# A change to a kernel

A Trainium2 kernel in raw Bass. Each change is traced through the code before it is run; then its result is given, and at the end why.

## The inputs

From the reference program:

~~~python
D_MODEL = 1024
BATCH = 1
SEQ = 256
DEPTH = 4
N_MIXERS = 3
N_MEM = 256
GRID_W = 64
HEAD_DIM = 64
ROPE_THETA = 10000.0
LN_EPS = 1e-5
RMS_EPS = 1e-6
MASK_VALUE = -1e30
FNET_GROUPS = 4
GQA_Q_HEADS = D_MODEL // HEAD_DIM
GQA_KV_HEADS = GQA_Q_HEADS // 4
Q_BLOCK = 128
DIL_PAIRS = ((128, 1), (512, 4), (2048, 16))
DIL_GROUPS = len(DIL_PAIRS)
DIL_HEADS = D_MODEL // HEAD_DIM
DIL_WIDTH = DIL_GROUPS * DIL_HEADS * HEAD_DIM
MEM_HEADS = 4
MEM_WIDTH = MEM_HEADS * HEAD_DIM
BRANCH_WIDTH = D_MODEL
INNER = BRANCH_WIDTH + MEM_WIDTH
TAIL = INNER + MEM_WIDTH
COLS_A = TAIL
COLS_B = GQA_Q_HEADS * HEAD_DIM + 2 * GQA_KV_HEADS * HEAD_DIM + TAIL
COLS_C = 3 * DIL_WIDTH + TAIL
N_LAYERS_A = (DEPTH + 2) // 3
N_LAYERS_B = (DEPTH + 1) // 3
N_LAYERS_C = DEPTH // 3
DEEPNORM_ALPHA = (2.0 * DEPTH) ** 0.25
DEEPNORM_BETA = (8.0 * DEPTH) ** -0.25
DEPTH_2 = 2
CHUNK = 128
D_MIX = D_MODEL
GMLP_HEADS = 4
GMLP_HEAD_DIM = 64
GMLP_W = GMLP_HEADS * GMLP_HEAD_DIM
SSD_HEADS = 6
def setup_inputs(seed=0):
    out = dict(first_inputs(seed))
    for name, value in second_inputs(seed + 1).items():
        if name != "x":
            out[name + "_2"] = value
    return out
def setup_inputs(seed=0):
    import zlib
    import numpy as np
    out = dict(_drawn_inputs(seed))
    spreads = {}
    factors = {'mem': 2.999,
     'w_mem_kv': 2.778,
     'q_norm_g': 8.0,
     'k_norm_g': 8.0,
     'gmlp_v_norm_g_2': 21.351,
     'gmlp_b_s_2': 8.0,
     'ssd_conv_b_2': 2.865,
     'ssd_norm_g_2': 4.023,
     'mla_q_norm_g_2': 8.0,
     'mla_kv_norm_g_2': 8.0,
     'final_norm_g_2': 22.465,
     'norm_mlp_g_2': 2.864}
    for name, (base, spread) in spreads.items():
        noise = np.random.default_rng([zlib.crc32(name.encode()), seed]).standard_normal(out[name].shape)
        drawn = base * np.exp(spread * noise) if base else spread * noise
        out[name] = __import__('jax').numpy.asarray(drawn.astype(out[name].dtype))
    for name, factor in factors.items():
        out[name] = (out[name] * factor).astype(out[name].dtype)
    return out
~~~

## The kernel

This version passes the check below. Parts that the changes do not touch are left out, as marked.

~~~python
from contextlib import ExitStack
import numpy as np
import concourse.bass as bass
from concourse import mybir
F32 = mybir.dt.float32
F32R = mybir.dt.float32r
I32 = mybir.dt.int32
ACT = mybir.ActivationFunctionType
ALU = mybir.AluOpType
AX = mybir.AxisListType
P = 128
S = 256
NB = S // P
D = 1024
KT = D // P
# ... lines 16 to 18 left out
BIG = 3.0e38
# ... lines 20 to 25 left out
PROBS = 4
# ... lines 27 to 29 left out
GW = D // 4
DIL_W = 3 * D
# ... lines 32 to 46 left out
HALF = GW // 2 + 1
RAW_SLOTS = 3
SPLIT_SLOTS = 3
# ... lines 50 to 101 left out
def build(nc, A, out):
    _, n_kept = constants()
    with ExitStack() as ctx:
# ... lines 105 to 109 left out
        h_hi = sb("h_hi", [P, KT, S], F32R)
        h_lo = sb("h_lo", [P, KT, S], F32R)
# ... lines 112 to 114 left out
        dft_hi = sb("dft_hi", [P, 2, 2 * HALF], F32R)
        dft_lo = sb("dft_lo", [P, 2, 2 * HALF], F32R)
# ... lines 117 to 121 left out
        N_COL_A, N_COL_B = 80, 106
        col_a = sb("col_a", [P, N_COL_A])
        col_b = sb("col_b", [P, N_COL_B])
# ... lines 125 to 128 left out
        split_t = sb("split_t", [P, 2, 512])
# ... lines 130 to 132 left out
        bank = [ctx.enter_context(nc.psum_tensor(f"bank{i}", [P, 512], F32)) for i in range(8)]
# ... lines 134 to 136 left out
        ident = K("ident")
        class Steps:
            def __init__(self, name):
                self.sem = ctx.enter_context(nc.semaphore(name))
                self.order, self.made, self.unit = {}, 0, {}
                every.append(self)
            def at(self, key):
                return self.order.setdefault(key, len(self.order) + 1)
            def after(self, key):
                return self.sem, self.at(key)
            def next(self, key):
                self.made += 1
                assert self.at(key) == self.made, (key, self.at(key), self.made)
                self.unit[key] = len(units) - 1
                return 1
        every = []
        product_done = Steps("product_done")
# ... lines 154 to 159 stand in the diff
        w_rounded = Steps("w_rounded")
        w_split = Steps("w_split")
        tables_rounded = Steps("tables_rounded")
        tables_split = Steps("tables_split")
        a_exp = Steps("a_exp")
        row_stats = Steps("row_stats")
# ... lines 166 to 168 left out
        rows_normal = Steps("rows_normal")
        rows_normal_v = Steps("rows_normal_v")
        h_rounded = Steps("h_rounded")
        h_ready = Steps("h_ready")
# ... lines 173 to 181 left out
        rope_read = Steps("rope_read")
        values_read = Steps("values_read")
        tokens_read = Steps("tokens_read")
        spectrum_read = Steps("spectrum_read")
# ... lines 186 to 216 left out
        unit_done = {}
        open_unit = {}
        down_done = {}
        left = {}
# ... lines 221 to 233 left out
        rows_b = arena[0:N_COL_B, 7428:7428 + P]
# ... lines 235 to 275 left out
        def S_(at, n):
            return stat[:, at:at + n]
# ... lines 278 to 282 left out
        def ln_cols(i):
            if i == 0:
                return col_a[:, 0:8], col_a[:, 8:16]
            return col_a[:, 16 + 8 * (i - 1):24 + 8 * (i - 1)], col_a[:, 48 + 8 * (i - 1):56 + 8 * (i - 1)]
        col_at, n_b = {}, 0
# ... lines 288 to 300 left out
        def rows_of(w, k0, kts, c0, n):
            return w[k0:k0 + kts * P, c0:c0 + n].rearrange("(k p) n -> p k n", p=P), kts, n
        LAYERS = [("a", 0), ("b", 0), ("c", 0), ("a", 1)]
        LAYER_NAMES = [f"{k}{j}" for k, j in LAYERS] + [("d0", "mix")]
        BY_SCALAR = [(0, 0), (0, 1), (1, 1)]
        C_SECTIONS = [("qk", 0), ("v", 0), ("qk", 1), ("gates",), ("qk", 2), ("v", 1), ("qk", 3)]
        C_EARLY_GATES = (4, 0, 1, "qm")
        C_PAIRS = [("d", 0, b) for b in range(NB)] + [("d", 1, b) for b in range(NB)] + [("d", 2, b) for b in range(NB)] + [("d", 3, b) for b in range(NB)]
# ... lines 309 to 316 left out
        C_BANK = {}
# ... lines 318 to 329 left out
        def attention_order(n, lags=LONG, steps="stv"):
            lag = dict(zip("stv", (0, *lags)))
            for i in range(n + lags[-1]):
                for what in steps:
                    if 0 <= i - lag[what] < n:
                        yield what, i - lag[what]
        A_GATE_BANK, A_SPECTRUM_BANK = (2, 5, 1, 2, 7), (0, 4, 6, 7)
        B_PAIRS = [("m", p) for p in range(2)] + [("h", p) for p in range(8)]
        B_OUT_BANK, B_TURN_BANK = 7, (3, 6)
        B_CHUNK_BANK = ((2, 3), (0, 2), (0, 1))
        def b_out_key(L, q):
            if q % 2 == 0:
# ... lines 342 to 346 left out
        def _(pe):
            def unit(source):
                u = len(units)
                units.append(source)
                pe.wait_ge(w_split.sem, w_split.at(u))
                slot, (_, kts, n) = u % SPLIT_SLOTS, source
                return u, [w[:, slot, 0:kts * n].rearrange("p (k n) -> p k n", k=kts) for w in (w_hi, w_lo)]
            def mm3(o, lhs, rhs, start, stop):
                nc.tensor.matmul(o, lhs[0], rhs[0], start=start, stop=False)
                nc.tensor.matmul(o, lhs[0], rhs[1], start=False, stop=False)
                return nc.tensor.matmul(o, lhs[1], rhs[0], start=False, stop=stop)
            def hT(k, b=None):
                cols = slice(0, S) if b is None else slice(b * P, (b + 1) * P)
                return h_hi[:, k, cols], h_lo[:, k, cols]
            def rT(k, b=None):
                cols = slice(0, S) if b is None else slice(b * P, (b + 1) * P)
# ... lines 363 to 375 left out
            def feature_major(key, b, source, act, reader=act_read, hidden=None):
# ... lines 377 to 383 left out
                step = kts if hidden is None else 2
# ... lines 385 to 393 left out
            def token_major(keys, banks, sources, act, reader=act_read, hidden=None, opened=True, closed=True):
# ... lines 395 to 400 left out
                for s, source in enumerate(sources):
                    u, w = unit(source)
                    _, kts, n = source
                    step = kts if hidden is None else 2
                    for k2, b in [(k2, b) for k2 in range(0, kts, step) for b in range(NB)]:
# ... lines 406 to 413 left out
                        if last_unit and closed:
                            i.then_inc(product_done.sem, product_done.next(keys[b]))
                        elif b == NB - 1:
                            i.then_inc(product_done.sem, product_done.next(("unit", u)))
# ... lines 418 to 427 left out
            def hidden_from_rows(L, b0):
                for b in range(NB):
                    for j in range(4):
                        if b == 0:
                            pe.wait_ge(rows_normal.sem, rows_normal.at((L, 0, j // 2)))
                            if b0 + j in left:
                                pe.wait_ge(*left[b0 + j])
                            left[b0 + j] = tiles_read.after((L, "zt", j))
                        elif j < 2:
                            pe.wait_ge(rows_normal_v.sem, rows_normal_v.at(L))
                        else:
                            pe.wait_ge(rows_normal.sem, rows_normal.at((L, 1, 1)))
                        for m in range(2):
                            k = 2 * j + m
# ... lines 442 to 447 stand in the diff
                        pe.wait_ge(*left[4 + j])
                    left[4 + j] = tiles_read.after((L, "zt", j))
                    for b in range(NB):
                        pe.wait_ge(dve_read.sem, dve_read.at((*added, n, b)))
                        for m in range(2):
                            k = 2 * j + m
                            i = nc.tensor.transpose(bank[4 + j][:, m * S + b * P:m * S + (b + 1) * P], x[:, b, k * P:(k + 1) * P], ident)
                    i.then_inc(product_done.sem, product_done.next((L, "zt", j)))
# ... lines 456 to 466 left out
            def out_unit(L, i, n, k0, kts, bs=range(NB)):
# ... lines 468 to 470 left out
                for b in bs:
# ... lines 472 to 477 left out
                    elif b == NB - 1:
                        m.then_inc(product_done.sem, product_done.next(("unit", u)))
# ... lines 480 to 487 left out
            nc.tensor.transpose(bank[0][:, 0:N_COL_A], rows_a, ident[0:N_COL_A, 0:N_COL_A])\
                .then_inc(product_done.sem, product_done.next(("cols", "a")))
# ... lines 490 to 496 left out
            left[5] = act_read.after(("mem", "v"))
            o = bank[5]
            for b in range(NB):
                for k in range(KT):
                    i = mm3(o[:, b * MEM_W:(b + 1) * MEM_W], rT(k, b), [a[:, k, :] for a in w], k == 0, k == KT - 1)
            i.then_inc(product_done.sem, product_done.next(("mem", "v")))
            unit_done[u] = ("mem", "v")
            for li, (kind, j) in enumerate(LAYERS):
# ... lines 505 to 514 stand in the diff
                    def spectrum():
# ... lines 516 to 532 stand in the diff
                        pe.wait_ge(dve_read.sem, dve_read.at((L, "f1", t, 1)))
                        n_b = A_SPECTRUM_BANK[t]
                        if n_b in left:
                            pe.wait_ge(*left[n_b])
                        left[n_b] = out_read.after((L, "f2", t))
                        o = bank[n_b]
# ... lines 539 to 603 left out
                    out_unit(L, li, 1, 8, 2)
                    out_unit(L, li, 1, 0, 4)
                    out_unit(L, li, 0, 4, 4)
                    out_unit(L, li, 1, 4, 4)
                elif kind == "b":
                    w = A["w_in_b"][0]
# ... lines 610 to 630 stand in the diff
                            for b in range(NB):
                                pe.wait_ge(roped.sem, roped.at((L, "q", t0 // 2, b)))
                            transposes((L, "qt", t), B_TURN_BANK[t % 2],
                                       [qkv[:, b, m * P:(m + 1) * P] for m in (2 * t, 2 * t + 1) for b in range(NB)], act_read)
# ... lines 635 to 685 left out
                            pair_turned(q - 2)
                        if q < len(B_PAIRS):
                            pair_scores(q)
# ... lines 689 to 697 stand in the diff
                    turn_k()
                    heads(1)
                    half_chunk(1, 1)
# ... lines 701 to 728 left out
                    out_unit(L, li, 1, 8, 2, (0,))
                    residual(L, 1, (1,))
                    out_unit(L, li, 1, 8, 2, (1,))
                    out_unit(L, li, 1, 0, 4)
                    out_unit(L, li, 0, 4, 4)
# ... lines 734 to 759 stand in the diff
                        banks = [C_BANK["v", vh, g, b] for b in range(NB)]
                        u, (hi, lo) = unit(rows_of(w, kh * 512, 4, 2 * DIL_W + g * D + vh * 512, 512))
                        for b in range(NB):
                            if kh == 0:
                                if banks[b] in left:
                                    pe.wait_ge(*left[banks[b]])
                                left[banks[b]] = values_read.after((L, "v", vh, g, b))
# ... lines 767 to 770 left out
                            elif b == 1:
                                m.then_inc(product_done.sem, product_done.next(("unit", u)))
# ... lines 773 to 805 left out
                    def pair_turned(q):
                        for par in range(2):
                            pe.wait_ge(probs_scaled.sem, probs_scaled.at((L, q, par)))
                            pr = c_slot(q, par)
                            cols = [b * S + k * P for k in range(2) for b in range(NB)] if C_PAIRS[q][0] == "m" else [k * P for k in range(4)]
# ... lines 811 to 902 left out
                    out_unit(L, li, 1, 8, 2, (0,))
                    out_unit(L, li, 1, 0, 4, (0,))
                    pair_values(q + 3)
                    residual(L, 1, (1,))
                    out_unit(L, li, 1, 8, 2, (1,))
# ... lines 908 to 914 stand in the diff
                for b in range(NB):
                    n_b = 2 * b + n
                    if j % 2 == 0:
                        if n_b in left:
                            pe.wait_ge(*left[n_b])
                        left[n_b] = act_read.after(("x", b, n))
# ... lines 921 to 947 left out
                            i.then_inc(product_done.sem, product_done.next(("unit", u)))
# ... lines 949 to 1116 left out
                            i.then_inc(product_done.sem, product_done.next(("unit", u)))
# ... lines 1118 to 1251 left out
        def _(act):
            def round_unit(u):
                _, kts, n = units[u]
                act.wait_ge(w_loaded[u % RAW_SLOTS], 16 * sum(len(units[n][0].shape) - 2 for n in range(u % RAW_SLOTS, u + 1, RAW_SLOTS)))
                if u >= SPLIT_SLOTS:
                    act.wait_ge(product_done.sem, product_done.at(unit_done[u - SPLIT_SLOTS]))
                nc.scalar.activation(w_hi[:, u % SPLIT_SLOTS, 0:kts * n], w_raw[:, u % RAW_SLOTS, 0:kts * n], ACT.Copy).then_inc(w_rounded.sem, w_rounded.next(u))
# ... lines 1259 to 1261 left out
            def evac(key, dst, src, func=ACT.Copy, scale=1.0, bias=0.0, ahead=SPLIT_SLOTS):
                round_weights(key, ahead)
                act.wait_ge(product_done.sem, product_done.at(key))
                args = {} if func == ACT.Copy else {"bias": bias}
                nc.scalar.activation(dst, src, func, scale=scale, **args).then_inc(act_read.sem, act_read.next(key))
            def flat2(a):
                return a.rearrange("p a b -> p (a b)")
            def hidden_hi(L, nxt, tiles, tiles_there):
                for j in range(4):
# ... lines 1271 to 1276 stand in the diff
                nc.scalar.activation(flat2(r_hi[:, 2 * j:2 * j + 2, :]), bank[4 + j][:, :], ACT.Copy).then_inc(split_hi.sem, split_hi.next(("mem", j)))
            round_unit(1)
            evac(("cols", "a"), col_a[:], bank[0][:, 0:N_COL_A])
            act.wait_ge(x_loaded, 256)
            for b, n in BY_SCALAR:
                act.wait_ge(row_stats.sem, row_stats.at(("in", b)))
                nc.scalar.activation(z[:, b, n * 512:(n + 1) * 512], x_in[:, b, n * 512:(n + 1) * 512], ACT.Identity,
                                     scale=S_(8 + b, 1), bias=S_(10 + b, 1)).then_inc(rows_normal.sem, rows_normal.next(("in", b, n)))
            hidden_hi("in", "a0", split_t, tiles_read)
            act.wait_ge(ident_loaded, 16)
            act.wait_ge(consts_loaded, 32)
            nc.scalar.activation(flat2(dft_hi[:, :, :]), const_once, ACT.Copy)
            nc.scalar.activation(ident_r[:], ident, ACT.Copy).then_inc(tables_rounded.sem, tables_rounded.next(0))
            evac(("mem", "k"), flat2(mkT[:, :, :]), bank[4][:, :])
            evac(("mem", "v"), flat2(mv[:, :, :]), bank[5][:, :])
# ... lines 1292 to 1298 stand in the diff
                            round_weights((L, "f1", g, 0), 1)
                            act.wait_ge(product_done.sem, product_done.at((L, "f1", g, 0)))
                            o = bank[2 * (g % 3)][:, 0:2 * HALF].rearrange("p (s k) -> p s k", s=2)
                            nc.scalar.activation(spectra[:, 0, g, 0, :, :], o[:, :, 0:P], ACT.Copy)
                            nc.scalar.activation(spectra[:, 0, g, 1, :, :], o[:, :, P:0:-1], ACT.Copy).then_inc(spectrum_read.sem, spectrum_read.next((L, "f1", g, 0)))
                    def pair_exp(q):
                        round_weights((L, "s", q, 1), SPLIT_SLOTS - 1)
                        for par in range(2):
                            act.wait_ge(product_done.sem, product_done.at((L, "s", q, par)))
                            act.wait_ge(row_max.sem, row_max.at((L, q, par)))
                            for b in range(NB):
                                n = 4 * (q % 3) + 2 * par + b
                                ins = nc.scalar.activation(b_slot(q, par)[:, b * S:(b + 1) * S], bank[4 + par][:, b * S:(b + 1) * S], ACT.Exp,
                                                           bias=S_(256 + n, 1), accum_out=S_(268 + n, 1))
# ... lines 1313 to 1336 left out
                elif kind == "b":
# ... lines 1338 to 1350 left out
                    def heads(q):
# ... lines 1352 to 1357 left out
                        if q < len(B_PAIRS):
                            round_weights((L, "s", q, 1), SPLIT_SLOTS - 1)
                            for par in range(2):
# ... lines 1361 to 1364 left out
                                for b in range(NB):
                                    n = 4 * (q % 3) + 2 * par + b
                                    ins = nc.scalar.activation(b_slot(q, par)[:, b * S:(b + 1) * S], bank[4 + par][:, b * S:(b + 1) * S], ACT.Exp,
                                                               bias=S_(256 + n, 1), accum_out=S_(268 + n, 1))
# ... lines 1369 to 1405 left out
                else:
                    def pair_exp(q):
                        kind, _, _ = C_PAIRS[q]
                        round_weights((L, "s", q, 1), 0)
                        for par in range(2):
# ... lines 1411 to 1421 left out
                            else:
                                act.wait_ge(dve_read.sem, dve_read.at((L, "s", q, par)))
                                nc.scalar.activation(pr, pr, ACT.Exp, scale=-1.0,
                                                     bias=S_(16 + 4 * sl, 1), accum_out=S_(32 + 4 * sl, 1)).then_inc(exp_done.sem, exp_done.next((L, q, par)))
# ... lines 1426 to 1465 left out
                    def v_section(vh, turned, before):
                        for i in range(6):
                            heads("v", vh, i, turned=(turned, 2) if i == before else None)
                            if i % 2:
                                if (vh, i) == (1, 1):
                                    act.wait_ge(product_done.sem, product_done.at((L, "ao", 1)))
                                for b in range(NB):
# ... lines 1473 to 1475 left out
                                    nc.scalar.activation(cv[:, b, i // 2, :], bank[C_BANK["v", vh, i // 2, b]][:, :], ACT.Copy).then_inc(values_read.sem, values_read.next(key))
# ... lines 1477 to 1480 left out
                    for n, u in enumerate(C_EARLY_GATES):
                        heads("gates", n, turned=(1, 2) if n == 1 else None)
                        if u == "qm":
                            round_weights((L, "qm"), 1)
                            act.wait_ge(product_done.sem, product_done.at((L, "qm")))
                            nc.scalar.activation(flat2(c_qmT), bank[C_BANK["gates", n, 0]][:, :], ACT.Copy, scale=0.125).then_inc(gate_read.sem, gate_read.next((L, "qm")))
# ... lines 1487 to 1503 left out
                        if q == C_TAIL + 1:
                            gate_raw(3, 2)
                    pair_turned(C_TAIL + 3)
# ... lines 1507 to 1519 stand in the diff
                if square_sum.made:
                    act.wait_ge(square_sum.sem, square_sum.made)
                nc.scalar.activation(squares, a, ACT.Square, accum_out=total).then_inc(square_sum.sem, square_sum.next(key))
            def half_squares(L, key, b, n):
                cols = slice(n * 512, (n + 1) * 512)
                row_squares(z[:, b, cols], x[:, b, cols], S_(2 * b + n, 1), (L, key, b, n))
            for l in range(2):
# ... lines 1527 to 1536 left out
                else:
# ... lines 1538 to 1540 left out
                    for n in range(2):
                        for b in range(NB):
                            act.wait_ge(dve_read.sem, dve_read.at(("d0", "dn", n, b)))
# ... lines 1544 to 1549 left out
                def pair_exp(p):
                    for h in (2 * p, 2 * p + 1):
# ... lines 1552 to 1554 left out
                        for b, (c0, c1) in enumerate(((0, P), (P, P + S))):
# ... lines 1556 to 1559 left out
                            nc.scalar.activation(prob[:, h % PROBS, c0:c1], masked[:, h % 2, c0:c1], ACT.Exp, scale=-1.0,
                                                        bias=S_(16 + 4 * (h % PROBS) + b, 1), accum_out=S_(32 + 4 * (h % PROBS) + b, 1)).then_inc(exp_done.sem, exp_done.next((L, h, b)))
# ... lines 1562 to 1635 left out
                act.wait_ge(product_done.sem, product_done.at((L, "at")))
                nc.scalar.activation(flat2(r_hi[:, 0:2, :]), bank[GATING_BANK][:, :], ACT.Copy).then_inc(split_hi.sem, split_hi.next((L, "at")))
# ... lines 1638 to 1675 left out
        def _(dve):
# ... lines 1677 to 1684 left out
            def product(key, ahead=SPLIT_SLOTS - 1):
                weights(key, ahead)
                dve.wait_ge(product_done.sem, product_done.at(key))
# ... lines 1688 to 1696 left out
            MUL, ADD, SUB = ALU.mult, ALU.add, ALU.subtract
# ... lines 1698 to 1709 left out
            def split_hidden(L, nxt, b0, gain, shift, natural=False, js=range(4), next_gain=None):
                tiles = split_t if next_gain is None else masked
                for j in range(js[0], js[-1] + 2):
                    if j in js:
                        product((L, "zt", j))
                        if j >= 2:
                            dve.wait_ge(h_ready.sem, h_ready.at((nxt, j - 2)))
                        if next_gain is not None and j >= 2:
                            product(("xt", 0) if j == 2 else ("x", 1, 0))
                        t = split_t[:, j % 2, :]
                        for m in range(2):
                            k = 2 * j + m
                            src, dst = bank[b0 + j][:, m * S:(m + 1) * S], t[:, m * S:(m + 1) * S]
                            if natural:
                                src = src.rearrange("p (a b c) -> p a b c", a=4, b=4)
                                dst = dst.rearrange("p (c b a) -> p a b c", a=4, b=4)
                            if shift is None:
                                ins = v.tensor_scalar(dst, src, gain[:, k:k + 1], None, MUL)
                            else:
                                ins = v.tensor_scalar(dst, src, gain[:, k:k + 1], shift[:, k:k + 1], MUL, ADD)
                        ins.then_inc(tiles_read.sem, tiles_read.next((L, "zt", j)))
                        if next_gain is not None:
                            dve.wait_ge(tiles_read.sem, tiles_read.made)
                            for m in range(2):
                                half = slice(m * S, (m + 1) * S)
                                ins = v.tensor_scalar(masked[:, j % 2, half], t[:, half], next_gain[:, 2 * j + m:2 * j + m + 1], None, MUL)
                            ins.then_inc(tiles_gained.sem, tiles_gained.next((L, "zt", j)))
                    if j - 1 in js:
                        pair = slice(2 * j - 2, 2 * j)
                        there = tiles_read if next_gain is None else tiles_gained
                        dve.wait_ge(there.sem, there.at((L, "zt", j - 1)))
# ... lines 1741 to 1746 stand in the diff
                for three in (3.0, 12.0, 768.0):
                    stt(t, y, a, y, MUL, MUL)
                    if three < 768.0:
                        stt(y, t, three, y, SUB, MUL)
                return v.scalar_tensor_tensor(y, t, three, y, SUB, MUL)
            def row_norm(L, b, factor=1.0):
# ... lines 1753 to 1756 left out
                v.scalar_tensor_tensor(S_(10 + b, 1), mean, -1.0, S_(8 + b, 1), MUL, MUL).then_inc(row_stats.sem, row_stats.next((L, b)))
            def normal_half(L, src):
                v.tensor_scalar(z[:, 1, 0:512], src, S_(154, 1), S_(9, 1), SUB, MUL).then_inc(rows_normal_v.sem, rows_normal_v.next(L))
            def gated(L, j, key, src, parts=range(3), ahead=SPLIT_SLOTS - 1):
                t, pair = split_t[:, 0, :], slice(2 * j, 2 * j + 2)
                for part in parts:
                    if part == 0:
                        product(key, ahead)
                        v.scalar_tensor_tensor(t, src, 1.0 / ALPHA, flat2(gate[:, pair, :]), MUL, MUL).then_inc(out_read.sem, out_read.next(key))
                    elif part == 1:
                        dve.wait_ge(out_read.sem, out_read.at(key))
                        v.tensor_copy(flat2(r_hi[:, pair, :]), t).then_inc(gated_hi.sem, gated_hi.next((L, j)))
                    else:
                        dve.wait_ge(gated_hi.sem, gated_hi.at((L, j)))
                        v.tensor_tensor(flat2(r_lo[:, pair, :]), t, flat2(r_hi[:, pair, :]).bitcast(F32), SUB).then_inc(r_ready.sem, r_ready.next((L, j)))
                        dve.wait_ge(r_ready.sem, r_ready.made)
# ... lines 1773 to 1788 left out
            dve.wait_ge(act_read.sem, act_read.at(("cols", "a")))
            split_hidden("in", "a0", 0, *ln_cols(0))
# ... lines 1791 to 1793 left out
            v.tensor_tensor(flat2(dft_lo[:, :, :]), const_once, flat2(dft_hi[:, :, :]).bitcast(F32), SUB).then_inc(tables_split.sem, tables_split.next("lo"))
            for li, (kind, j) in enumerate(LAYERS):
                L = f"{kind}{j}"
                if kind == "a":
                    for g in range(4):
                        product((L, "f1", g, 1))
                        o = bank[2 * (g % 3) + 1][:, 0:2 * HALF].rearrange("p (s k) -> p s k", s=2)
                        v.tensor_copy(spectra[:, 1, g, 0, :, :], o[:, :, 0:P])
                        v.tensor_copy(spectra[:, 1, g, 1, :, :], o[:, :, P:0:-1]).then_inc(dve_read.sem, dve_read.next((L, "f1", g, 1)))
                    for q in range(2):
                        for par in range(2):
                            product((L, "s", q, par), 1)
                            v.tensor_reduce(S_(256 + 4 * q + 2 * par, 2), bank[4 + par][:, :].rearrange("p (b k) -> p b k", b=NB), AX.X, ALU.max, negate=True)\
# ... lines 1807 to 1816 left out
                    for of in (4, 0, 1, 2, 3):
                        key, n_b = ((L, "mo"), B_OUT_BANK) if of == 4 else ((L, "f2", of), A_SPECTRUM_BANK[of])
# ... lines 1819 to 2004 left out
                for n in range(2):
                    for b in range(NB):
                        product((L, "wo", n, b))
# ... lines 2008 to 2017 stand in the diff
                product(key)
                xx = x[:, b, n * 512:(n + 1) * 512]
                ins = v.tensor_tensor(xx, xx, o[:, :], ADD) if factor is None else v.scalar_tensor_tensor(xx, o[:, :], factor, xx, MUL, ADD)
                ins.then_inc(dve_read.sem, dve_read.next(key))
# ... lines 2022 to 2028 left out
            for l in range(2):
# ... lines 2030 to 2032 left out
                def latent(i, nm, a, c0, n):
# ... lines 2034 to 2039 left out
                    dve.wait_ge(latent_normal.sem, latent_normal.made)
                val, low, dt = S_(256, 12), S_(76, 12), S_(452, 12)
                def step_inputs():
# ... lines 2043 to 2046 left out
                    dve.wait_ge(steps_in.sem, steps_in.made)
# ... lines 2048 to 2339 left out
~~~

## The check

Each version is built for the chip and then run in the instruction-level simulator with its race detector on. The run must end, and the outputs must be finite and agree with the reference within bounds. A version can fail by a data race, a semaphore race, a deadlock, NaN or inf, wrong values, a read of memory that it has not written, or a refusal by the build. The simulator fills memory that was never written with NaN and refuses most reads of bytes that still belong to an earlier tile.

## Change 1, to the kernel above

~~~diff
--- before.py
+++ after.py
@@ -154,6 +154,7 @@
         act_read = Steps("act_read")
         dve_read = Steps("dve_read")
         tiles_read = Steps("tiles_read")
+        tiles_scaled = Steps("tiles_scaled")
         state_read = Steps("state_read")
         gating_read = Steps("gating_read")
         out_read = Steps("out_read")
@@ -442,6 +443,43 @@
                             i = nc.tensor.transpose(bank[b0 + j][:, m * S + b * P:m * S + (b + 1) * P], z[:, b, k * P:(k + 1) * P], ident)
                         if b == NB - 1:
                             i.then_inc(product_done.sem, product_done.next((L, "zt", j)))
+            def turn_rows(L, b):
+                for j in range(4):
+                    n_b = 4 + 2 * b + j // 2
+                    if b == 1 and j < 2:
+                        pe.wait_ge(rows_normal_v.sem, rows_normal_v.at(L))
+                    else:
+                        pe.wait_ge(rows_normal.sem, rows_normal.at((L, b, j // 2)))
+                    if j % 2 == 0:
+                        if n_b in left:
+                            pe.wait_ge(*left[n_b])
+                        (tiles_scaled if b == 0 else tiles_read).at((L, "zt", b, j))
+                        left[n_b] = (tiles_scaled if b == 0 else tiles_read).after((L, "zt", b, j + 1))
+                    for k in (2 * j, 2 * j + 1):
+                        i = nc.tensor.transpose(bank[n_b][:, k % 4 * P:(k % 4 + 1) * P], z[:, b, k * P:(k + 1) * P], ident)
+                    i.then_inc(product_done.sem, product_done.next((L, "zt", b, j)))
+            def chunk_by_halves(before, L, keys, banks, sources, reader):
+                opened = []
+                for b in range(NB):
+                    if banks[b] in left:
+                        pe.wait_ge(*left[banks[b]])
+                    left[banks[b]] = reader.after(keys[b])
+                    for kh in range(2):
+                        if b == 0:
+                            opened.append(unit(sources[kh]))
+                        u, (hi, lo) = opened[kh]
+                        for k in range(4):
+                            if k % 2 == 0:
+                                pe.wait_ge(h_ready.sem, h_ready.at((L, b, 2 * kh + k // 2)))
+                            m = mm3(bank[banks[b]][:, :], hT(4 * kh + k, b), (hi[:, k, :], lo[:, k, :]), kh + k == 0, kh == 1 and k == 3)
+                        if kh == 1:
+                            m.then_inc(product_done.sem, product_done.next(keys[b]))
+                            unit_done[u] = keys[b]
+                        elif b == 1:
+                            m.then_inc(product_done.sem, product_done.next(("unit", u)))
+                            unit_done[u] = ("unit", u)
+                        else:
+                            turn_rows(before, 1)
             def stream_tiles(L, added, n):
                 for j in (2 * n, 2 * n + 1):
                     if 4 + j in left:
@@ -505,10 +543,10 @@
                 L = f"{kind}{j}"
                 if li == 1:
                     pe.wait_ge(rows_b_loaded, 16 * ROW_B_DMAS)
-                    if 3 in left:
-                        pe.wait_ge(*left[3])
-                    left[3] = act_read.after(("cols", "b"))
-                    nc.tensor.transpose(bank[3][:, 0:N_COL_B], rows_b, ident[0:N_COL_B, 0:N_COL_B])\
+                    if 2 in left:
+                        pe.wait_ge(*left[2])
+                    left[2] = act_read.after(("cols", "b"))
+                    nc.tensor.transpose(bank[2][:, 0:N_COL_B], rows_b, ident[0:N_COL_B, 0:N_COL_B])\
                         .then_inc(product_done.sem, product_done.next(("cols", "b")))
                 if kind == "a":
                     w = A["w_in_a"][j]
@@ -516,17 +554,18 @@
                         if j == 0:
                             pe.wait_ge(consts_loaded, 32)
                             pe.wait_ge(tables_split.sem, tables_split.at("lo"))
-                        for g in range(4):
-                            for b in range(NB):
-                                n_b = 2 * (g % 3) + b
-                                if n_b in left:
-                                    pe.wait_ge(*left[n_b])
-                                left[n_b] = (spectrum_read if b == 0 else dve_read).after((L, "f1", g, b))
-                                if j == 1 and b == 0:
-                                    pe.wait_ge(h_ready.sem, h_ready.at((L, g)))
-                                for k in range(2):
-                                    i = mm3(bank[n_b][:, 0:2 * HALF], hT(2 * g + k, b), (dft_hi[:, k, :], dft_lo[:, k, :]), k == 0, k == 1)
-                                i.then_inc(product_done.sem, product_done.next((L, "f1", g, b)))
+                        for g, b in [(g, b) for g in range(4) for b in range(NB)] if j == 0 else [(g, b) for b in range(NB) for g in range(4)]:
+                            n_b = 2 * (g % 3) + b
+                            if n_b in left:
+                                pe.wait_ge(*left[n_b])
+                            left[n_b] = (spectrum_read if b == 0 else dve_read).after((L, "f1", g, b))
+                            if j == 1:
+                                pe.wait_ge(h_ready.sem, h_ready.at((L, b, g)))
+                            for k in range(2):
+                                i = mm3(bank[n_b][:, 0:2 * HALF], hT(2 * g + k, b), (dft_hi[:, k, :], dft_lo[:, k, :]), k == 0, k == 1)
+                            i.then_inc(product_done.sem, product_done.next((L, "f1", g, b)))
+                            if (j, b, g) == (1, 0, 1):
+                                turn_rows(LAYER_NAMES[li - 1], 1)
                     def tokens(t):
                         dt = K("dft_tok").rearrange("p (b s c) -> p b s c", b=NB, s=3)
                         pe.wait_ge(spectrum_read.sem, spectrum_read.at((L, "f1", t, 0)))
@@ -610,21 +649,17 @@
                     def half_chunk(c, kh):
                         banks = B_CHUNK_BANK[c]
                         u, (hi, lo) = unit(rows_of(w, kh * 512, 4, c * 512, 512))
-                        step = 2 if c == 2 else 4
-                        for k2 in range(0, 4, step):
-                            if c == 2:
-                                pe.wait_ge(h_ready.sem, h_ready.at((L, 2 * kh + k2 // 2)))
-                            for b in range(NB):
-                                if kh + k2 == 0:
-                                    if banks[b] in left:
-                                        pe.wait_ge(*left[banks[b]])
-                                    left[banks[b]] = tokens_read.after((L, "p", c, b))
-                                for k in range(k2, k2 + step):
-                                    m = mm3(bank[banks[b]][:, :], hT(4 * kh + k, b), (hi[:, k, :], lo[:, k, :]), kh + k == 0, kh == 1 and k == 3)
-                                if kh == 1 and k2 + step == 4:
-                                    m.then_inc(product_done.sem, product_done.next((L, "p", c, b)))
-                                elif k2 + step == 4 and b == 1:
-                                    m.then_inc(product_done.sem, product_done.next(("unit", u)))
+                        for b in range(NB):
+                            if kh == 0:
+                                if banks[b] in left:
+                                    pe.wait_ge(*left[banks[b]])
+                                left[banks[b]] = tokens_read.after((L, "p", c, b))
+                            for k in range(4):
+                                m = mm3(bank[banks[b]][:, :], hT(4 * kh + k, b), (hi[:, k, :], lo[:, k, :]), kh + k == 0, kh == 1 and k == 3)
+                            if kh == 1:
+                                m.then_inc(product_done.sem, product_done.next((L, "p", c, b)))
+                            elif b == 1:
+                                m.then_inc(product_done.sem, product_done.next(("unit", u)))
                         unit_done[u] = (L, "p", c, 1) if kh == 1 else ("unit", u)
                     def turn_q(t0):
                         for t in (t0, t0 + 1):
@@ -689,9 +724,10 @@
                     def gate(u, b, halves=range(2)):
                         for half in halves:
                             feature_half((L, "gate", u), b, rows_of(w, 0, KT, 1536 + u * 256, 256), half, gate_read)
-                    for c in (2, 0):
-                        for kh in range(2):
-                            half_chunk(c, kh)
+                    chunk_by_halves(LAYER_NAMES[li - 1], L, [(L, "p", 2, b) for b in range(NB)], B_CHUNK_BANK[2],
+                                    [rows_of(w, kh * 512, 4, 1024, 512) for kh in range(2)], tokens_read)
+                    for kh in range(2):
+                        half_chunk(0, kh)
                     feature_major((L, "qm"), 1, rows_of(w, 0, KT, 1536 + INNER, MEM_W), hT)
                     heads(0)
                     half_chunk(1, 0)
@@ -734,26 +770,29 @@
                     out_unit(L, li, 1, 4, 4)
                 else:
                     w = A["w_in_c"][0]
+                    def qk_source(c, g, kh):
+                        at = g * D + c * 256
+                        return w[kh * 512:(kh + 1) * 512, 0:2 * DIL_W].rearrange("(k p) (s n) -> p k s n", p=P, s=2)[:, :, :, at:at + 256], 4, 512
                     def half_chunk(c, i):
                         g, kh = i // 2, i % 2
                         banks = [C_BANK["qk", c, g, b] for b in range(NB)]
-                        at = g * D + c * 256
-                        u, (hi, lo) = unit((w[kh * 512:(kh + 1) * 512, 0:2 * DIL_W].rearrange("(k p) (s n) -> p k s n", p=P, s=2)[:, :, :, at:at + 256], 4, 512))
-                        step = 2 if (c, g) == (0, 0) else 4
-                        for k2 in range(0, 4, step):
-                            if step == 2:
-                                pe.wait_ge(h_ready.sem, h_ready.at((L, 2 * kh + k2 // 2)))
-                            for b in range(NB):
-                                if kh + k2 == 0:
-                                    if banks[b] in left:
-                                        pe.wait_ge(*left[banks[b]])
-                                    left[banks[b]] = rope_read.after((L, "p", c, g, b))
-                                for k in range(k2, k2 + step):
-                                    m = mm3(bank[banks[b]][:, :], hT(4 * kh + k, b), (hi[:, k, :], lo[:, k, :]), kh + k == 0, kh == 1 and k == 3)
-                                if kh == 1 and k2 + step == 4:
-                                    m.then_inc(product_done.sem, product_done.next((L, "p", c, g, b)))
-                                elif k2 + step == 4 and b == 1:
-                                    m.then_inc(product_done.sem, product_done.next(("unit", u)))
+                        if (c, g) == (0, 0):
+                            if kh == 0:
+                                chunk_by_halves(LAYER_NAMES[li - 1], L, [(L, "p", c, g, b) for b in range(NB)], banks,
+                                                [qk_source(c, g, k) for k in range(2)], rope_read)
+                            return
+                        u, (hi, lo) = unit(qk_source(c, g, kh))
+                        for b in range(NB):
+                            if kh == 0:
+                                if banks[b] in left:
+                                    pe.wait_ge(*left[banks[b]])
+                                left[banks[b]] = rope_read.after((L, "p", c, g, b))
+                            for k in range(4):
+                                m = mm3(bank[banks[b]][:, :], hT(4 * kh + k, b), (hi[:, k, :], lo[:, k, :]), kh + k == 0, kh == 1 and k == 3)
+                            if kh == 1:
+                                m.then_inc(product_done.sem, product_done.next((L, "p", c, g, b)))
+                            elif b == 1:
+                                m.then_inc(product_done.sem, product_done.next(("unit", u)))
                         unit_done[u] = (L, "p", c, g, 1) if kh == 1 else ("unit", u)
                     def half_values(vh, i):
                         g, kh = i // 2, i % 2
@@ -908,7 +947,13 @@
                     out_unit(L, li, 1, 0, 4, (1,))
                     out_unit(L, li, 0, 4, 4)
                     out_unit(L, li, 1, 4, 4)
-                hidden_from_rows(L, 4)
+                if li < len(LAYERS) - 1:
+                    for b in range(NB):
+                        for j in range(4):
+                            h_ready.at((LAYER_NAMES[li + 1], b, j))
+                    turn_rows(L, 0)
+                else:
+                    hidden_from_rows(L, 4)
             for j in range(4):
                 pe.wait_ge(tiles_read.sem, tiles_read.at((L, "zt", j)))
                 n = j // 2
@@ -1271,6 +1316,30 @@
                     act.wait_ge(tiles_there.sem, tiles_there.at((L, "zt", j)))
                     nc.scalar.activation(flat2(h_hi[:, 2 * j:2 * j + 2, :]), tiles[:, j % 2, :], ACT.Copy)\
                         .then_inc(h_rounded.sem, h_rounded.next((nxt, j)))
+            def tile_slot(j):
+                return split_t[:, j // 2, j % 2 * 256:j % 2 * 256 + 256].rearrange("p (m s) -> p m s", m=2)
+            def half_hi(nxt, b, j, there):
+                act.wait_ge(there.sem, there.made if there is tiles_scaled else there.at((L, "zt", b, j)))
+                nc.scalar.activation(h_hi[:, 2 * j:2 * j + 2, b * P:(b + 1) * P], tile_slot(j), ACT.Copy).then_inc(h_rounded.sem, h_rounded.next((nxt, b, j)))
+            def normal_rows(L, b, n):
+                act.wait_ge(row_stats.sem, row_stats.at((L, b)))
+                nc.scalar.activation(z[:, b, n * 512:(n + 1) * 512], bank[2 * n + b][:, :], ACT.Identity,
+                                     scale=S_(8 + b, 1), bias=S_(10 + b, 1)).then_inc(rows_normal.sem, rows_normal.next((L, b, n)))
+            def hidden_halves_hi(L, nxt, gain, shift):
+                normal_rows(L, 0, 0)
+                normal_rows(L, 0, 1)
+                for j in range(4):
+                    if j == 2:
+                        normal_rows(L, 1, 1)
+                    act.wait_ge(product_done.sem, product_done.at((L, "zt", 0, j)))
+                    for m in range(2):
+                        k = 2 * j + m
+                        ins = nc.scalar.activation(tile_slot(j)[:, m, :], bank[4 + j // 2][:, k % 4 * P:(k % 4 + 1) * P], ACT.Identity,
+                                                   scale=gain[:, k:k + 1], bias=shift[:, k:k + 1])
+                    ins.then_inc(tiles_scaled.sem, tiles_scaled.next((L, "zt", 0, j)))
+                    half_hi(nxt, 0, j, tiles_scaled)
+                for j in range(4):
+                    half_hi(nxt, 1, j, tiles_read)
             round_unit(0)
             for j in range(4):
                 act.wait_ge(product_done.sem, product_done.at(("mem", "t", j)))
@@ -1292,7 +1361,7 @@
             for li, (kind, j) in enumerate(LAYERS):
                 L = f"{kind}{j}"
                 if li == 1:
-                    evac(("cols", "b"), col_b[:], bank[3][:, 0:N_COL_B])
+                    evac(("cols", "b"), col_b[:], bank[2][:, 0:N_COL_B])
                 if kind == "a":
                     def spectrum():
                         for g in range(4):
@@ -1507,13 +1576,11 @@
                     act.wait_ge(gate_read.sem, gate_read.at((L, "gate", 3)))
                     nc.scalar.activation(flat2(gate[:, 6:8, :]), flat2(gate[:, 6:8, :]), ACT.Silu).then_inc(gate_ready.sem, gate_ready.next((L, "late")))
                 round_weights((L, "wo", 1, 0), SPLIT_SLOTS - 1)
-                for b, n in BY_SCALAR:
-                    act.wait_ge(row_stats.sem, row_stats.at((L, b)))
-                    nc.scalar.activation(z[:, b, n * 512:(n + 1) * 512], bank[2 * n + b][:, :], ACT.Identity,
-                                         scale=S_(8 + b, 1), bias=S_(10 + b, 1)).then_inc(rows_normal.sem, rows_normal.next((L, b, n)))
                 if li < len(LAYERS) - 1:
-                    hidden_hi(L, LAYER_NAMES[li + 1], split_t, tiles_read)
+                    hidden_halves_hi(L, LAYER_NAMES[li + 1], *ln_cols(li + 1))
                 else:
+                    for b, n in BY_SCALAR:
+                        normal_rows(L, b, n)
                     hidden_hi(L, LAYER_NAMES[li + 1], masked, tiles_gained)
                 round_weights((L, "wo", 1, 1))
             def row_squares(squares, a, total, key):
@@ -1741,6 +1808,29 @@
                         dve.wait_ge(h_rounded.sem, h_rounded.at((nxt, j - 1)))
                         v.tensor_tensor(flat2(h_lo[:, pair, :]), tiles[:, (j - 1) % 2, :], flat2(h_hi[:, pair, :]).bitcast(F32), SUB)\
                             .then_inc(h_ready.sem, h_ready.next((nxt, j - 1)))
+                dve.wait_ge(h_ready.sem, h_ready.made)
+            def tile_slot(j):
+                return split_t[:, j // 2, j % 2 * 256:j % 2 * 256 + 256].rearrange("p (m s) -> p m s", m=2)
+            def hidden_halves(L, nxt, gain, shift):
+                def half_lo(b, j):
+                    pair, cols = slice(2 * j, 2 * j + 2), slice(b * P, (b + 1) * P)
+                    dve.wait_ge(h_rounded.sem, h_rounded.at((nxt, b, j)))
+                    v.tensor_tensor(h_lo[:, pair, cols], tile_slot(j), h_hi[:, pair, cols].bitcast(F32), SUB).then_inc(h_ready.sem, h_ready.next((nxt, b, j)))
+                half_lo(0, 0)
+                normal_half(L, bank[1][:, :])
+                for j in range(1, 4):
+                    half_lo(0, j)
+                for j in range(5):
+                    if j < 4:
+                        product((L, "zt", 1, j))
+                        dve.wait_ge(h_ready.sem, h_ready.at((nxt, 0, j)))
+                        for m in range(2):
+                            k = 2 * j + m
+                            ins = v.tensor_scalar(tile_slot(j)[:, m, :], bank[6 + j // 2][:, k % 4 * P:(k % 4 + 1) * P], gain[:, k:k + 1], shift[:, k:k + 1], MUL, ADD)
+                        ins.then_inc(tiles_read.sem, tiles_read.next((L, "zt", 1, j)))
+                    if j:
+                        dve.wait_ge(tiles_read.sem, tiles_read.at((L, "zt", 1, j - 1)))
+                        half_lo(1, j - 1)
                 dve.wait_ge(h_ready.sem, h_ready.made)
             def rsqrt_col(y, a, t):
                 ts(y.bitcast(I32), a.bitcast(I32), -0.5, float(0x5F3759DF - 2 ** 31), MUL, ADD)
@@ -2008,10 +2098,10 @@
                         link(v.bn_stats(S_(128 + 12 * b + 6 * n, 6), bank[2 * n + b][:, :]))
                         if n == 1:
                             row_norm(L, b, factor=ALPHA)
-                normal_half(L, bank[1][:, :])
                 if li < len(LAYERS) - 1:
-                    split_hidden(L, LAYER_NAMES[li + 1], 4, *ln_cols(li + 1))
+                    hidden_halves(L, LAYER_NAMES[li + 1], *ln_cols(li + 1))
                 else:
+                    normal_half(L, bank[1][:, :])
                     dve.wait_ge(act_read.sem, act_read.at(("cols", "b")))
                     split_hidden(L, LAYER_NAMES[li + 1], 4, *ln_cols(li + 1), natural=True, next_gain=col("mix", 0))
             def add_rows(key, n, b, o, factor=None):
~~~

### Trace

1. Hunks in order.
- New `tiles_scaled` Steps semaphore.
- PE gains `turn_rows` (banks 4,5 for b=0; 6,7 for b=1) and `chunk_by_halves`.
- The "cols b" transpose moves from bank 3 to bank 2.
- `spectrum` for j=1 runs b-major, waits on `h_ready` (L,b,g), and turns rows of b=1 after (b,g)=(0,1).
- b layer: chunk 2 goes through `chunk_by_halves`, and `half_chunk` loses its `h_ready` wait.
- c layer: the same for (c,g)=(0,0).
- End of a layer: preregistered `h_ready` keys, then `turn_rows(L, 0)`.
- ACT gains `tile_slot`, `half_hi`, `normal_rows`, `hidden_halves_hi`; the "cols b" evac reads bank 2.
- DVE gains `hidden_halves`; `normal_half` moves inside it, after `half_lo(0, 0)`.

2. Key orders, since `at` numbers a key at first mention and `next` asserts the number. `h_ready` is registered (0,0)..(0,3),(1,0)..(1,3); DVE makes `half_lo(0,0..3)` and then `half_lo(1,0..3)`, the same order. In `turn_rows`, j=0 registers key 0 and then 1, and j=2 registers 2 and then 3; ACT makes `tiles_scaled` 0,1,2,3 and DVE makes `tiles_read` 0,1,2,3. `rows_normal` is mentioned (0,0),(0,1),(1,1) and ACT makes it so. `h_rounded` is made by ACT in the order 0,0 to 1,3. The assertions hold on the printed lines.

3. Tile slots. `split_t[:, j // 2, j % 2 * 256:...]` gives j=0 row 0 columns 0-255, j=1 row 0 256-511, j=2 row 1 0-255, j=3 row 1 256-511: four disjoint slots of 2x128. For b=1, DVE overwrites slot j after `h_ready.at((nxt, 0, j))`, which follows `half_lo(0,j)`, which waited on `h_rounded` (0,j), so ACT's read is finished too. ACT's own read-after-write is held by `there.made` for `tiles_scaled`. No race here.

4. New ACT operands: `scale=gain[:, k:k+1]` and the shift come from `col_a`, which ACT itself wrote in the "cols a" evac. Is that write ordered with the read? DVE waits `act_read` ("cols","a") before `split_hidden("in")`, whose `tiles_read` ACT waits for in `hidden_hi("in", ...)`. The chain closes. [P,1] pointer scale and bias with a PSUM input are legal for an activation.

5. Banks. Rows for b=0 read banks 0 and 2 (ACT); b=1 reads bank 3 (ACT) and bank 1 (DVE). The "cols b" transpose into bank 2 comes after `turn_rows(L, 0)`, which waited for `rows_normal` (L,0,1), the reader of bank 2. `B_CHUNK_BANK[2]` is (0,1): b=0 writes bank 0 after `h_ready` (L,0,·), past its reader; b=1 writes bank 1 after `h_ready` (L,1,·), past `rows_normal_v`. Chunk 0 uses banks 2 and 3 later and waits for the evac of bank 2. In a1, b=0 uses 0,2,4,0 and b=1 uses 1,3,5,1; bank 4 is held by `left`, and g=3's wait on `spectrum_read` comes after the turn. `C_BANK` for qk 0 is left out.

6. Now the waits around the new turn in layer b. Let U be the last unit of a0, `out_unit(L, li, 1, 4, 4)`. PE: `turn_rows(a0, 0)`, "cols b", then `chunk_by_halves`. At b=0, kh=0 it calls `unit(sources[0])`, which appends U+1, multiplies k=0..3, then falls to `else: turn_rows(before, 1)`. Inside, `product_done.next((L, "zt", b, j))` executes `self.unit[key] = len(units) - 1`, so the four (a0,"zt",1,j) keys carry unit U+1. The earlier `hidden_from_rows` keys carried U, since no unit had been opened.

7. Who uses that number? DVE: `product((L, "zt", 1, j))` runs `weights(key, ahead)` with `ahead=SPLIT_SLOTS - 1`, i.e. 2, before its wait on the product. The body of `weights` is left out, as is that of `round_weights`. Both take a key and a lookahead; `unit` exists to turn a key into a unit. Reading both as "up to unit[key] + ahead", DVE must split through U+3 before it scales the first b=1 tile, and splitting needs the rounded high half from ACT, `w_rounded` for U+3.

8. What has ACT rounded by then? `round_weights((L, "wo", 1, 0), SPLIT_SLOTS - 1)`: that key is made in the last out unit, U, so through U+2. Next is `hidden_halves_hi`, and only after it `round_weights((L, "wo", 1, 1))`, whose larger default would reach U+3. `hidden_halves_hi` ends with `half_hi(nxt, 1, j, tiles_read)`, which waits on `tiles_read` (L,"zt",1,0).

9. The cycle: ACT at `half_hi(nxt, 1, 0)` waits for DVE's `tiles_read`; DVE is in `weights` for ("zt",1,0), waiting for `w_rounded` of U+3; ACT's rounding of U+3 stands behind the waiting `half_hi`. An engine's waits are met in program order, so neither moves. PE then stalls at `h_ready` (L,1,0).

10. Does it depend on inclusive or exclusive counting? If both helpers exclude the end, ACT has U+1 and DVE asks for U+2: the same gap of one. It disappears only if ACT's helper reaches one unit further than DVE's for the same lookahead. Before the change, ACT's lookahead 2 on "wo" met DVE's lookahead 2 on "zt", both at unit U: an exact match that either shared convention satisfies. The change raises the DVE key to U+1 and leaves the ACT call as it was.

11. The other layers. In a1 the turn is inside `spectrum`, which opens no unit, so the key stays at U and no cycle arises. Layer c uses `chunk_by_halves` and repeats the b case, but layer b comes first.

12. Could DVE have split U+3 earlier? Its preceding `product((L, "wo", n, b))` carries unit U with lookahead 2, reaching U+2 at most. Could ACT have rounded U+3 earlier? `round_unit(U+3)` waits for the product of unit U and no printed ACT line before `hidden_halves_hi` asks for it.

13. Weighing: slots, key orders, operands and printed banks close. The open fault is the lookahead: the turned keys sit one unit later, and DVE demands a rounded unit that ACT issues only behind its own wait on DVE. It would occur on every schedule at the a0 to b0 boundary. The hidden bodies of `weights` and `round_weights` leave some doubt. The forecast is a deadlock.

Verdict before the run: it deadlocks (chance of passing: 33 in 100).

### Result

The version failed with a data race.

~~~text
PsumBankConflict: PSUM bank conflict (core 0): Activation READ(bank4) and the earlier PE WRITE(bank4) both use PSUM bank 4, partitions 0-31, and nothing orders them: the earlier instruction is PE instruction #685 and engine Activation is only synchronized with PE instructions through #683.
Prior Instruction I-830 :  PE Matmult out=[dt.float32@bank4_set+384:[[512, 128], [1, 128]]] in=[dt.float32@const_set:[[4096, 128], [1, 128]], dt.float32@arena_set+2432:[[9676, 128], [1, 128]]] start_tensor_calc=True stop_tensor_calc=True is_transpose=True tile_size=(128, 128) tile_position=(0, 0)  update:S[product_done]++1
Current Instruction I-9281 : ACT Activation wait:S[product_done]>=48 out=[dt.float32@split_t_set:[[1024, 128], [1, 128]]] in=[dt.float32@bank4_set:[[512, 128], [1, 128]], dt.float32@col_a_set+48:[[80, 128], [1, 1]], dt.float32@col_a_set+16:[[80, 128], [1, 1]], 0] func=ActivationFunctionType.Identity 
~~~

## Trying a fix

ACT reads bank4 after `product_done` 48, which orders PE only through #683; PE #685 writes bank4 from column 384, k=3, in j=1. `turn_rows` puts two j in one bank (`n_b = 4 + 2 * b + j // 2`) and increments after each, while `hidden_halves_hi` waits for its own j. So j=0 is read while PE still writes columns 256-511: disjoint columns, same bank. `n_b` together with that wait set it off. Readers must wait for the odd j closing the bank; only the waits change. DVE's `product((L, "zt", 1, j))` has the same slip on banks 6 and 7. Step 9's cycle likely lies behind it: with the turned keys on unit U+1, lookahead 1 asks only for U+2, which ACT's "wo" call covers.

~~~diff
--- before.py
+++ after.py
@@ -1332,5 +1332,5 @@
                     if j == 2:
                         normal_rows(L, 1, 1)
-                    act.wait_ge(product_done.sem, product_done.at((L, "zt", 0, j)))
+                    act.wait_ge(product_done.sem, product_done.at((L, "zt", 0, j | 1)))
                     for m in range(2):
                         k = 2 * j + m
@@ -1823,5 +1823,5 @@
                 for j in range(5):
                     if j < 4:
-                        product((L, "zt", 1, j))
+                        product((L, "zt", 1, j | 1), 1)
                         dve.wait_ge(h_ready.sem, h_ready.at((nxt, 0, j)))
                         for m in range(2):
~~~

Each reader now starts after PE's last write to its bank. The odd j needs the same normalised half row as the even j, so the later wait adds no circular dependency. Lookahead 1 leaves DVE at U+2, as before the change. The doubt is in the left-out parts: `weights`, `round_weights`, and the banks in `C_BANK`, which layer c now writes before the b=1 rows are all normalised. A pass is more likely than not. Chance of passing: 70 in 100.

The patched version passed the check.

The run confirms that waiting for the odd j clears the conflict; the patched version was not run on a chip. The patch cures it, giving up the overlap of an even tile's read with the odd tile's transposes. "only the waits change" is false: the DVE edit also lowers `ahead` to 1. That part guesses at the left-out `weights`, and neither it nor the bank 6 and 7 wait was run alone.

## Why change 1 failed

The rule is in the message and in the Trainium skill's "PSUM — Partial Sum Buffer": a TensorE write and a ScalarE read in one bank and quadrant collide even at disjoint columns, the run ends with an error, and reads mostly return wrong data. On the hardware the collision occurs when the two accesses overlap in time. Before the change `bank[b0 + j]` gave each j its own bank, with one increment after its last transpose.

The trace in hindsight. Step 5 is incomplete, and "printed banks close" in step 13 is false. Step 5 asked whether earlier readers of a bank had finished. It never set a bank's own second tile against the read of its first. Step 1 had already noted "banks 4,5 for b=0; 6,7 for b=1": four tiles per block in two banks. `if j % 2 == 0` beside `i.then_inc(...)` on every j was the sign to follow.

The lookahead cycle of steps 6 to 10, on which step 13 rests its forecast of a deadlock, stays untested: the conflict came first, at ACT's first scaled tile, and the patched version lowered the lookahead in the same try. On step 7's reading of the left-out `weights`, `product((L, "zt", 1, j | 1), 1)` asks for U+2 where the turned keys carry U+1, but only for U+1 where they stay at U, as step 11 has it for a1. There the request is not as before the change, though DVE already stands at U+2 from `product((L, "wo", n, b))`. The pass shows that lookahead 1 is enough, not that it was needed.

To carry over. When a change packs two separately signalled tiles into one PSUM bank, check that something orders each tile's accesses against another engine's accesses to the other tile wherever the two share a quadrant, reads against reads included. Disjoint columns do not keep them apart: they collide when the accesses overlap in time.
